# A change to a kernel

A Trainium2 kernel in raw Bass. Each change is traced through the code before it is run; then its result is given, and at the end why.

## The inputs

From the reference program:

~~~python
D_MODEL = 1024
BATCH = 1
SEQ = 256
DEPTH = 2
N_EVEN = (DEPTH + 1) // 2
N_ODD = DEPTH // 2
MLSTM_HEADS = 4
MLSTM_HEAD_DIM = 128
MLSTM_W = MLSTM_HEADS * MLSTM_HEAD_DIM
MLSTM_CHUNK = 128
CONV_K = 4
NSA_HEADS = 8
NSA_GROUPS = 2
NSA_HPG = NSA_HEADS // NSA_GROUPS
NSA_HEAD_DIM = 64
NSA_W = NSA_HEADS * NSA_HEAD_DIM
NSA_KV_W = NSA_GROUPS * NSA_HEAD_DIM
CMP_LEN = 32
CMP_STRIDE = 16
CMP_HIDDEN = 128
SEL_BLOCK = 64
SEL_TOPK = 16
WINDOW = 512
Q_BLOCK = 128
ROPE_THETA = 500000.0
ROPE_DIM = NSA_HEAD_DIM // 4
EVEN_MIX_W = MLSTM_W + NSA_W
MLSTM_SPLITS = (MLSTM_W,) * 5 + (MLSTM_HEADS, MLSTM_HEADS)
NSA_SPLITS = (NSA_W,) + (NSA_KV_W,) * 6 + (3 * NSA_HEADS, NSA_W)
MLSTM_COLS = sum(MLSTM_SPLITS)
NSA_COLS = sum(NSA_SPLITS)
EVEN_IN_COLS = MLSTM_COLS + NSA_COLS
HGRN_HEADS = 8
HGRN_HEAD_DIM = 128
HGRN_W = HGRN_HEADS * HGRN_HEAD_DIM
HGRN_CHUNK = 64
ODD_IN_COLS = 4 * HGRN_W
EPS = 1e-6
NEG = -1e30
DEPTH_2 = 1
N_META = 16
BLOCK = 128
HEAD_DIM = 64
D_FF = 2816
def setup_inputs(seed=0):
    out = dict(first_inputs(seed))
    for name, value in second_inputs(seed + 1).items():
        if name != "x":
            out[name + "_2"] = value
    return out
def setup_inputs(seed=0):
    import zlib
    import numpy as np
    out = dict(_drawn_inputs(seed))
    spreads = {}
    factors = {'mlstm_conv_b': 8.0,
     'mlstm_head_norm': 8.0,
     'nsa_q_norm': 8.0,
     'nsa_k_norm': 8.0,
     'cmp_k_pos': 8.0,
     'cmp_v_pos': 3.322,
     'hgrn_head_norm': 4.989,
     'ffn1_norm_2': 7.26,
     'mix_norm_2': 4.452,
     'rwkv_w_up_2': 4.806,
     'rwkv_k_k_2': 200.0,
     'rwkv_k_a_2': 3.846,
     'rwkv_lnx_w_2': 195.586,
     'rwkv_lnx_b_2': 194.794,
     'ffn2_norm_2': 27.916,
     'final_norm_2': 22.902}
    for name, (base, spread) in spreads.items():
        noise = np.random.default_rng([zlib.crc32(name.encode()), seed]).standard_normal(out[name].shape)
        drawn = base * np.exp(spread * noise) if base else spread * noise
        out[name] = __import__('jax').numpy.asarray(drawn.astype(out[name].dtype))
    for name, factor in factors.items():
        out[name] = (out[name] * factor).astype(out[name].dtype)
    return out
~~~

## The kernel

This version passes the check below. Parts that the changes do not touch are left out, as marked.

~~~python
from contextlib import ExitStack
import numpy as np
import concourse.bass as bass
from concourse import mybir
F32 = mybir.dt.float32
F32R = mybir.dt.float32r
BF16 = mybir.dt.bfloat16
U32 = mybir.dt.uint32
ALU = mybir.AluOpType
ACT = mybir.ActivationFunctionType
AX = mybir.AxisListType
P = 128
D = 1024
KT = D // P
T = 256
TM = 16
TT = T + TM
# ... lines 18 to 20 left out
NCMP = 15
FF = 2816
FT = FF // P
SLOTS = 4
# ... lines 25 to 31 stand in the diff
H_UNITS = 32
GU_UNITS = 2 * FT
DN_UNITS = FT
P_UNITS = 26
# ... lines 36 to 39 left out
U_H = U_EO + KT
U_HO = U_H + H_UNITS
U_F1 = U_HO + KT
U_P = U_F1 + GU_UNITS + DN_UNITS
U_PO = U_P + P_UNITS
U_F2 = U_PO + KT
N_UNITS = U_F2 + GU_UNITS + DN_UNITS
E_KC, E_NQK, E_VSW, E_QK, E_V, E_SMALL, E_OZ, E_NZ = 0, 2, 8, 10, 18, 22, 23, 31
# ... lines 48 to 56 left out
G_PO = G_P + P_UNITS
G_F2 = G_PO + KT
# ... lines 59 to 64 stand in the diff
    return U_E + j + (C_UNITS if j >= C_AFTER else 0)
def _offsets(parts):
    at, out = 0, {}
# ... lines 68 to 76 left out
    ("kpos", 16), ("vpos", 16)])
ROW, NROW = _offsets([("fbias", 4), ("vs", 128), ("vw", 128), ("v", 512), ("iv", 1024)])
# ... lines 79 to 85 stand in the diff
def constants():
    c = np.zeros((P, NCST), np.float32)
    def put(name, a):
        c[:a.shape[0], CST[name]:CST[name] + a.shape[1]] = a
    i = np.arange(P)
    row, col = i[:, None], i[None, :]
# ... lines 92 to 97 left out
    def rope(pos):
        half = 8
        inv = (500000.0 ** (-np.arange(half, dtype=np.float32) / np.float32(half))).astype(np.float32)
# ... lines 101 to 128 left out
    ok = (np.arange(NCMP)[None, None, :] * 16 + 31 <= (np.arange(2)[None, :, None] * P + i[:, None, None]))
    put("cok", ok.reshape(P, -1) * 1.0)
# ... lines 131 to 142 stand in the diff
    f = {k: np.asarray(v) for k, v in i.items()}
    ev_w, ev_b = f["ev_w_in"][0], f["ev_b_in"][0]
    nsa = 2568
    r = np.arange
    pair = [np.concatenate([r(64) + 64 * j, r(64) + 64 * (4 + j)]) for j in range(4)]
# ... lines 148 to 156 left out
    at = [0]
# ... lines 158 to 179 left out
    rows = np.concatenate([r(512)] + [512 + pair[j] for j in range(4)])
# ... lines 181 to 199 left out
    for name, key in (("ffn1", "ffn1_norm_2"), ("mix", "mix_norm_2"), ("ffn2", "ffn2_norm_2"), ("final", "final_norm_2"),
                      ("conv_b", "mlstm_conv_b"), ("mnorm", "mlstm_head_norm"), ("hnorm", "hgrn_head_norm"),
                      ("w0", "rwkv_w0_2"), ("a0", "rwkv_a0_2"), ("k_k", "rwkv_k_k_2"), ("k_a", "rwkv_k_a_2"),
                      ("r_k", "rwkv_r_k_2"), ("lnx_w", "rwkv_lnx_w_2"), ("lnx_b", "rwkv_lnx_b_2")):
# ... lines 204 to 223 left out
    row = np.zeros((1, NROW), np.float32)
# ... lines 225 to 238 left out
ONCE = {
# ... lines 240 to 246 left out
        "gn_rs"),
    "VectorE": (
# ... lines 249 to 254 stand in the diff
        return even_unit(g - G_E) + 1
    for g0, u0, n in ((G_EO, U_EO, KT), (G_H, U_H, H_UNITS), (G_HO, U_HO, KT),
# ... lines 257 to 262 left out
def program(nc, stream, vec_d, row_d, mat_d, cst_d, x_d, out_d):
    with ExitStack() as ctx:
        def sb(name, shape, dt=F32, at=ctx):
            return at.enter_context(nc.sbuf_tensor(name, shape, dt))
        sems = {}
        def S(name):
            for engine, names in ONCE.items():
                if name in names:
                    name = engine + "_once"
            if name not in sems:
                sems[name] = ctx.enter_context(nc.semaphore(name))
            return sems[name]
        def once(name):
            for names in ONCE.values():
                if name in names:
                    return S(name), names.index(name) + 1
# ... lines 279 to 295 left out
        rstd = sb("rstd", [P, TT])
        ps = ctx.enter_context(nc.psum_tensor("ps", [P, 8, 512], F32))
        b1 = ExitStack()
        row = sb("row", [P, NROW], at=b1)
# ... lines 300 to 363 left out
        pr = sb("pr", [P, 14, 1 + TT], at=mx)
        pA = sb("pA", [P, 4, TT], at=mx)
        pK = sb("pK", [P, 4, TT], at=mx)
        pT = sb("pT", [P, 4, TT], at=mx)
        yT = sb("yT", [P, 4, TT], at=mx)
        eL = sb("eL", [P, 4, 5], at=mx)
        state = sb("state", [P, 2, 4, 64], at=mx)
        AR = hT[:].rearrange("p (m w) t -> p m w t", w=2)
        BK = sq[:].rearrange("p (m w) t -> p m w t", w=2)
        att = ExitStack()
        pC = sb("pC", [P, 4, TT], at=att)
        pD = sb("pD", [P, 4, TT], at=att)
# ... lines 376 to 381 left out
        zp = sb("zp", [P, 3, 432], at=att)
# ... lines 383 to 401 stand in the diff
        def C(name, n=P, rows=P):
            at = CST[name]
            return cst[0:rows, at:at + n] if at < CST1 else cst1[0:rows, at - CST1:at - CST1 + n]
        def mid(ap, n):
            return ap.unsqueeze(1).broadcast_to([ap.shape[0], n, ap.shape[-1]])
        def end(ap, n):
            return ap.unsqueeze(2).broadcast_to([ap.shape[0], ap.shape[1], n])
        def in_order(eng, own):
            n = {}
            def step(ins, sem=own):
                key = next((e for e, names in ONCE.items() if sem in names), sem)
                n[key] = n.get(key, 0) + 1
                assert key == sem or once(sem)[1] == n[key], sem
                ins.then_inc(S(sem), 1)
                eng.wait_ge(S(sem), n[key])
# ... lines 417 to 419 left out
        def _(sp):
# ... lines 421 to 425 left out
            sp.dma_start(row[:], row_d.broadcast_to([P, NROW])).then_inc(S("consts_in"), 16)
# ... lines 427 to 430 left out
            with sp.Fori(1, rounds) as it:
                for s in range(SLOTS):
                    sp.wait_ge(S("w_split"), it * SLOTS + (s + 1 - SLOTS))
                    sp.dma_start(ring[:, s, :], stream[it * SLOTS + s]).then_inc(S(f"w_ready{s}"), 16)
            for u in range(rounds * SLOTS, N_UNITS):
                sp.wait_ge(S("w_split"), u - SLOTS + 1)
                sp.dma_start(ring[:, u % SLOTS, :], stream[u]).then_inc(S(f"w_ready{u % SLOTS}"), 16)
            sp.wait_ge(S("norm_h"), len(NORMS) * KT)
            sp.dma_start(out_d, hT[:, :, TM:TT]).then_inc(S("out_done"), 16)
            sp.wait_ge(S("out_done"), 16)
        @block.gpsimd
        def _(pool):
            def low(s, u):
                pool.wait_ge(S("w_high"), u + 1)
                nc.gpsimd.tensor_tensor(wlo[:, s, :], ring[:, s, :], whi[:, s, :].bitcast(F32),
                                        ALU.subtract).then_inc(S("w_split"), 1)
            def lows(u0, u1):
                r0, r1 = -(-u0 // SLOTS), u1 // SLOTS
                for u in range(u0, r0 * SLOTS):
                    low(u % SLOTS, u)
                if r1 > r0:
                    with pool.Fori(r0, r1) as it:
                        for s in range(SLOTS):
                            low(s, it * SLOTS + s)
                for u in range(r1 * SLOTS, u1):
                    low(u % SLOTS, u)
            def decays(lev):
# ... lines 458 to 463 left out
                if lev < 8:
                    nc.gpsimd.tensor_tensor(d, cv, cv[:, :, b - 1:b].broadcast_to([P, n, 2 * b]), ALU.subtract).then_inc(S("lev_d"), 1)
                else:
# ... lines 467 to 472 stand in the diff
            lows(U_H + H_IV + 6, U_HO)
            decays(2)
# ... lines 475 to 481 stand in the diff
                return nc.tensor.matmul(out, lhsT, rhs, start=start, stop=stop, skip_group_check=True)
# ... lines 483 to 510 left out
            def token_pair(u, g, ready):
# ... lines 512 to 515 left out
                for tt in range(2):
                    for k in range(KT):
                        pe.wait_ge(S(ready[0]), ready[1] + k + 1)
                        tok, at = slice(TM + tt * P, TM + tt * P + P), slice(k * P, (k + 1) * P)
# ... lines 520 to 572 left out
                    m = nc.tensor.transpose(ps[:, 5, tt * 32:tt * 32 + 32], smallT[0:32, tt * P:(tt + 1) * P], C("ident")[0:32, 0:32])
# ... lines 574 to 705 left out
                    feature_tile(u0 + m, g0 + m, t0, ("mix_split", nth * KT))
# ... lines 707 to 797 left out
                                m = nc.tensor.transpose(ps[:, 4 + tt, jj * P:(jj + 1) * P], sbv[:, jj, tt * P:(tt + 1) * P], C("ident"))
# ... lines 799 to 807 left out
            def sticks():
                pe.wait_ge(*once("a_th"))
                for h in range(11):
# ... lines 811 to 842 left out
                    if h >= 3:
# ... lines 844 to 846 left out
                        if r >= 2:
                            pe.wait_ge(S("sb_out"), r - 1)
                        mm(o[:, 0:272], sbvt[:, 0, r * 64:r * 64 + 64], A[:, 0:272], True, False)
                        mm(o[:, 128:272], sbvt[:, 1, r * 64:r * 64 + 64], A[:, 272:416], False, False)
                        mm(o[:, 256:272], sbvt[:, 2, r * 64:r * 64 + 64], A[:, 416:432], False, True).then_inc(S("sb_av"), 1)
# ... lines 852 to 956 stand in the diff
                pe.wait_ge(*once("bonus_in"))
# ... lines 958 to 990 left out
        def _(act):
            step, act_n = in_order(act, "act_step")
            def func(out, in_, f, sem="act_step", **kw):
                step(nc.scalar.activation(out, in_, f, **kw), sem)
# ... lines 995 to 1232 left out
            def sticks():
# ... lines 1234 to 1245 left out
                for h in range(12):
# ... lines 1247 to 1261 left out
                    if h >= 4:
                        r = h - 4
                        a = 64 * (r % 2)
                        act.wait_ge(S("sb_av"), r + 1)
                        func(mixT[a:a + 64, r // 2, :], ps[a:a + 64, 6 + r % 2, 0:TT], ACT.Copy, "sb_out")
# ... lines 1267 to 1294 stand in the diff
                nc.scalar.preload_act_table_set(LOG_EXP)
                func(pT[:], ps[:, 0:4, 0:TT], ACT.Ln, scale=1.0 / 64, bias=eps[:, 1:2])
# ... lines 1297 to 1315 left out
        def _(dve):
            step, dve_n = in_order(dve, "dve_step")
            def tt(out, a, b, op, sem="dve_step"):
                step(nc.vector.tensor_tensor(out, a, b, op), sem)
            def ts(out, a, s1, s2, op0, op1=None, sem="dve_step"):
                if op1 is None:
                    step(nc.vector.tensor_scalar(out, a, s1, s2, op0), sem)
                else:
                    step(nc.vector.tensor_scalar(out, a, s1, s2, op0, op1), sem)
            def stt(out, a, s, b, op0, op1, sem="dve_step"):
                step(nc.vector.scalar_tensor_tensor(out=out, in0=a, scalar=s, in1=b, op0=op0, op1=op1), sem)
# ... lines 1327 to 1352 left out
            def mix_split(k, c0):
                step(nc.vector.tensor_copy(aH[:, k, c0:TT], mixT[:, k, c0:TT]))
                tt(aL[:, k, c0:TT], mixT[:, k, c0:TT], aH[:, k, c0:TT].bitcast(F32), ALU.subtract, "mix_split")
# ... lines 1356 to 1361 left out
                step(nc.vector.tensor_copy(ident_bf[:], C("ident")), "setup")
# ... lines 1363 to 1626 left out
            def mixer_in():
# ... lines 1628 to 1636 left out
                for j in range(4):
                    ts(pK[:, j, :], k[:, j, :], V("k_k", j), None, ALU.mult, sem="kk_raw")
            def sticks():
                k = pr[:, 4:8, 1:1 + TT]
                flat = lambda t: t[:].rearrange("p a b -> p (a b)")
                def gates():
# ... lines 1643 to 1647 left out
                    ts(pT[:, 0:2, :], ps[:, 2:4, 0:TT], 1e-24, None, ALU.max, sem="kk_n2")
                def lengths():
                    dve.wait_ge(*once("kk_ss2"))
                    ts(pT[:, 2:4, :], ps[:, 2:4, 0:TT], 1e-24, None, ALU.max, sem="kk_n2b")
# ... lines 1652 to 1665 left out
                def rho():
                    dve.wait_ge(*once("e_c"))
                    step(nc.vector.tensor_copy(eL[:, :, 0:4], pT[:, :, RW_CHUNK - 1:4 * RW_CHUNK:RW_CHUNK]))
# ... lines 1669 to 1675 stand in the diff
                def kappa():
                    tt(BK[:, :, 1, :], k, pC[:], ALU.mult, "bk_ready")
                between = (gates, lengths, None, keys, scaled_keys, cumulative, exclusive, rho, alpha, beta, kappa)
                for h in range(11):
# ... lines 1680 to 1685 left out
                    if h < 8:
# ... lines 1687 to 1690 left out
                        tt(zp[:, h % 3, :], zl[:, h % 2, :], C("sbok", 432), ALU.mult, "sb_sp")
# ... lines 1692 to 1768 stand in the diff
                    stt(yT[:, j, :], ps[:, j, 0:TT], -1.0 / 64, yT[:, j, :], ALU.mult, ALU.add, "gn_d")
# ... lines 1770 to 1814 left out
~~~

## The check

Each version is built for the chip and then run in the instruction-level simulator with its race detector on. The run must end, and the outputs must be finite and agree with the reference within bounds. A version can fail by a data race, a semaphore race, a deadlock, NaN or inf, wrong values, a read of memory that it has not written, or a refusal by the build. The simulator fills memory that was never written with NaN and refuses most reads of bytes that still belong to an earlier tile. The race detector takes semaphore waits and drains, with what follows from them, as order. Queue order serves between TensorE's matmuls and transposes, except in the row-tile case below; on another engine it does not order a compute instruction's write after an earlier compute instruction's read, whatever the distance. It also counts as data races, when nothing orders them, two engines on one PSUM bank and 32-partition quadrant, reads included; two matmuls from different row tiles of one tiling mode into one bank and quadrant; and two Pool instructions in which different Q7 cores both read or both write the same 16 partitions, the cores being counted from each operand's start partition. A wait on an engine's compute instruction covers its earlier compute instructions. Most reads of SBUF or PSUM bytes last written under another tensor's name are refused, padding included.

## Change 1, to the kernel above

~~~diff
--- before.py
+++ after.py
@@ -25,7 +25,8 @@
 LEVELS = (1, 2, 4, 8, 16, 32, 64)
 RW_CHUNK = 64
 RW_CHUNKS = [(c, min(RW_CHUNK, TT - c)) for c in range(0, TT, RW_CHUNK)]
-TILES2 = [(0, 128), (128, 128), (256, 16)]
+RW_LEVELS = LEVELS[1:6]
+RW_GROUPS = ((0, 8), (8, 8), (16, 1))
 DECAY = float(np.exp(-0.5))
 E_UNITS = 35
 C_UNITS = 4
@@ -59,6 +60,8 @@
 OWNER = (E_OWNER + "v" * KT + H_OWNER + "v" * KT + "v" * (GU_UNITS + KT) + "a" * P_UNITS
          + "v" * KT + "v" * (GU_UNITS + KT))
 MM_BANKS = 4
+def chunk_bank(c):
+    return (2, 3, 6, 7)[c]
 def drained(owner, g):
     return OWNER[:g + 1].count(owner)
 def even_unit(j):
@@ -79,7 +82,7 @@
 MAT, NMAT = _offsets([("w2k", 64), ("w2v", 64), ("wup", 512), ("gup", 512)])
 CST, NCST = _offsets([
     ("ident", 128), ("ones", 128), ("blk", 128), ("ge", 128),
-    ("sbok", 432), ("rwmask", 512), ("rlev", 6 * 128), ("rlevt", 128), ("istack", 64),
+    ("sbok", 432), ("rwmask", 192), ("rwtail", 192), ("rlev", 6 * 64), ("rlevt", 64), ("istack", 64),
     ("le", 128), ("gt", 128), ("cos", 256), ("sin", 256), ("rot", 128), ("dup0", 128), ("dup1", 128),
     ("pick", 512), ("cosc", NCMP), ("sinc", NCMP), ("cneg", 2 * NCMP), ("cok", 2 * NCMP), ("hlev", 7 * 128)])
 CST1 = CST["le"]
@@ -131,12 +134,15 @@
     put("cneg", np.where(ok, 0.0, -BIG).reshape(P, -1))
     lev = [((row // (2 * b) == col // (2 * b)) & (row % (2 * b) < b) & (col % (2 * b) >= b)) for b in LEVELS]
     put("hlev", np.concatenate(lev, 1) * 1.0)
-    put("rlev", np.concatenate([m.T for m in lev[:6]], 1) * 1.0)
-    put("rlevt", lev[0] * 1.0)
     strict, incl = (row < col), (row <= col)
     put("sbok", np.concatenate([strict, np.ones((P, 144)), strict, np.ones((P, 16)), strict[:, :16]], 1) * 1.0)
-    same = row // RW_CHUNK == col // RW_CHUNK
-    put("rwmask", np.concatenate([strict & same, incl & same] * 2, 1) * 1.0)
+    inner, t = row % 64, col[:, :64]
+    for name, same in (("rwmask", 64), ("rwtail", TM)):
+        near = inner // same == t // same
+        put(name, np.concatenate([(inner <= t) & near, (inner < t) & near, (inner <= t) & near], 1) * 1.0)
+    part = [m[np.arange(P) % 64][:, :64] for m in lev[:6]]
+    put("rlev", np.concatenate([m[:64].T[np.arange(P) % 64] for m in part], 1) * 1.0)
+    put("rlevt", part[0] * 1.0)
     put("istack", (row % 64 == np.arange(64)[None, :]) * 1.0)
     return c
 def pack(i):
@@ -249,6 +255,12 @@
         "hx_x", "hx_arg", "gelu_ready", "kc_n", "logf", "kc_ready", "cmp_sub", "cmp_p", "lb_arg", "f_read",
         "q_ready", "kk_n2", "kk_n2b", "cum", "cum_x", "bonus_in", "g_in", "bonus_out"),
 }
+def groups_at(b):
+    return (0, 1, 2) if b < TM else (0, 1)
+def level_count(li, g):
+    return sum(len(groups_at(b)) for b in RW_LEVELS[:li]) + g + 1
+def last_level(g):
+    return max(li for li, b in enumerate(RW_LEVELS) if g in groups_at(b))
 NORMS = ("norm0", "norm1", "ffn1", "mix", "ffn2", "final")
 def used_by(g):
     if G_E <= g < G_E + E_UNITS:
@@ -383,19 +395,22 @@
         zA = sb("zA", [P, 2, 432], at=att)
         att.close()
         rw = ExitStack()
-        rA = sb("rA", [P, 8, 512], at=rw)
-        rN0 = sb("rN0", [P, 8, P], at=rw)
-        rG = sb("rG", [P, 8, P], at=rw)
-        rI = sb("rI", [P, 8, P], at=rw)
-        rN = sb("rN", [P, 2, 8, P], at=rw)
-        rX = sb("rX", [P, 8, P], at=rw)
-        rWA = sb("rWA", [P, 8, P], at=rw)
-        rUM = rX
-        tok = sb("tok", [P, 3, 512], at=rw)
-        phi = sb("phi", [P, 2, 4, 64], at=rw)
-        psi = sb("psi", [P, 2, 4, 64], at=rw)
-        rR = sb("rR", [P, 4, P], at=rw)
+        rA = sb("rA", [P, 17, 192], at=rw)
+        rN0 = sb("rN0", [P, 17, 64], at=rw)
+        rGI = sb("rGI", [P, 2, 17, 64], at=rw)
+        rN = sb("rN", [P, 2, 17, 64], at=rw)
+        rX = sb("rX", [P, 17, 64], at=rw)
+        rWA = sb("rWA", [P, 17, P], at=rw)
+        rUM = rWA
+        tokv = sb("tokv", [P, 17, 64], at=rw)
+        tokb = rN[:].rearrange("p w q t -> p (w q t)")[:, 0:2048].rearrange("p (w g) -> p w g", w=2)
+        phi = sb("phi", [P, 3, 4, 64], at=rw)
+        rR = rN0[:].rearrange("p q t -> p (q t)").rearrange("p (j t) -> p j t", j=4)
         rw.close()
+        tail = pT[:].rearrange("p a b -> p (a b)")
+        tailA = tail[:, 0:128].rearrange("p (w t) -> p w t", w=2)
+        tailB = tail[:, 128:256].rearrange("p (w t) -> p w t", w=2)
+        tailV = tail[:, 256:320]
         mx.close()
         def V(name, i=0):
             return vec[:, VEC[name] + i:VEC[name] + i + 1]
@@ -467,6 +482,20 @@
                     nc.gpsimd.tensor_tensor(d[:, :, 0:b], cv[:, :, 0:b], cv[:, :, b - 1:b].broadcast_to([P, n, b]),
                                             ALU.subtract).then_inc(S("lev_d"), 1)
                     nc.gpsimd.tensor_copy(d[:, :, b:], cv[:, :, b:]).then_inc(S("lev_d"), 1)
+            def inverse_starts():
+                one = C("istack", 64).unsqueeze(1).broadcast_to([P, 17, 64])
+                pool.wait_ge(S("bk_ready"), 2)
+                pool.wait_ge(S("sb_out"), 8)
+                for i in range(2):
+                    nc.gpsimd.tensor_copy(rGI[:, i], one).then_inc(S("r_fill"), 1)
+                for li in range(5):
+                    if li == 0:
+                        pool.wait_ge(S("r_n0"), 3)
+                    if li >= 2:
+                        pool.wait_ge(S("r_x"), level_count(li - 2, len(groups_at(RW_LEVELS[li - 2])) - 1))
+                    m = C("rlev", 6 * 64)[:, (li + 1) * 64:(li + 2) * 64]
+                    nc.gpsimd.tensor_tensor(rN[:, li % 2], rN0[:], m.unsqueeze(1).broadcast_to([P, 17, 64]),
+                                            ALU.mult).then_inc(S("r_n"), 1)
             lows(0, U_H + H_IV + 6)
             pool.wait_ge(*once("q_ready"))
             decays(1)
@@ -475,7 +504,9 @@
             lows(U_HO, U_HO + SLOTS)
             for lev in range(3, 9):
                 decays(lev)
-            lows(U_HO + SLOTS, N_UNITS)
+            lows(U_HO + SLOTS, U_PO + SLOTS)
+            inverse_starts()
+            lows(U_PO + SLOTS, N_UNITS)
         @block.tensor
         def _(pe):
             def mm(out, lhsT, rhs, start=True, stop=True):
@@ -852,105 +883,176 @@
             def rwkv():
                 pe.wait_ge(S("bk_ready"), 2)
                 pe.wait_ge(S("sb_out"), 8)
-                nth = [0]
-                for tau, (t0, n) in enumerate(TILES2):
-                    ar = lambda h: AR[64 * (h % 2):64 * (h % 2) + 64, h // 2, :, t0:t0 + n]
-                    bk = lambda h, w: BK[64 * (h % 2):64 * (h % 2) + 64, h // 2, w, t0:t0 + n]
-                    if tau:
-                        pe.wait_ge(S("y_done"), tau)
-                    for h in range(8):
-                        m = mm(ps[0:n, 6 + h % 2, (h // 2) * n:(h // 2 + 1) * n], ar(h)[:, 0, :], bk(h, 0))
+                halves = [slice(64 * i, 64 * i + 64) for i in range(2)]
+                whole = range(4)
+                def ar(a, j, c, w):
+                    return AR[halves[a], j, w, 64 * c:64 * c + 64]
+                def bk(a, j, c, w):
+                    return BK[halves[a], j, w, 64 * c:64 * c + 64]
+                for p in range(2):
+                    for j in whole:
+                        for e in range(2):
+                            for a in range(2):
+                                at = p * 256 + j * 64
+                                m = mm(ps[halves[e], 6 + a, at:at + 64], ar(a, j, 2 * p + e, 0), bk(a, j, 2 * p + e, 0))
                     m.then_inc(S("r_ab"), 1)
-                    for h in range(8):
-                        b = h % 6
-                        if h >= 6:
-                            pe.wait_ge(S("r_mask"), 8 * tau + h - 5)
-                        o = ps[0:n, b, 0:4 * n].rearrange("p (k w t) -> p k w t", k=2, w=2)
-                        mm(o[:, 0], bk(h, 0), ar(h))
-                        mm(o[:, 1], bk(h, 1), ar(h)).then_inc(S("r_mats"), 1)
-                    for w in range(4):
-                        b = 2 + w
-                        pe.wait_ge(S("r_mask"), 8 * tau + b + 1)
-                        for j in range(4):
-                            src = (AR[:, j, 0, t0:t0 + n], BK[:, j, 0, t0:t0 + n], BK[:, j, 1, t0:t0 + n],
-                                   pr[:, 8 + j, 1 + t0:1 + t0 + n])[w]
-                            m = nc.tensor.transpose(ps[0:n, b, j * P:(j + 1) * P], src, C("ident"))
-                        m.then_inc(S("r_tok"), 1)
-                    pe.wait_ge(S("r_tokc"), 4 * tau + 4)
-                    pe.wait_ge(S("r_mask"), 8 * tau + 8)
-                    for h in range(8):
-                        q = (h % 2) * 4 + h // 2
-                        m = mm(ps[0:n, 6, h * 64:h * 64 + 64], rA[0:n, q, 2 * n:3 * n], tok[0:n, 2, h * 64:h * 64 + 64])
+                for i, (p, a) in enumerate(((0, 0), (0, 1), (1, 0), (1, 1))):
+                    b = (0, 2, 4, 0)[i]
+                    if i == 3:
+                        pe.wait_ge(S("r_mask"), 1)
+                    for j in whole:
+                        for w in range(2):
+                            for e in range(2):
+                                c, at = 2 * p + e, (j % 2) * 256 + w * 128
+                                m = mm(ps[halves[e], b + j // 2, at:at + 128].rearrange("p (w t) -> p w t", w=2), bk(a, j, c, w),
+                                       AR[halves[a], j, :, 64 * c:64 * c + 64])
+                    m.then_inc(S("r_mats"), 1)
+                pe.wait_ge(S("r_mask"), 2)
+                pe.wait_ge(S("r_tail"), 2)
+                for a in range(2):
+                    mm(ps[halves[a], 2, 256:320], tailA[halves[a], 0, :], tailB[halves[a], 0, :])
+                    for w in range(2):
+                        m = mm(ps[halves[a], 2, w * 128:w * 128 + 128], tailB[halves[a], w, :],
+                               tailA[halves[a], :, :].rearrange("p w t -> p (w t)"))
+                m.then_inc(S("r_mats"), 1)
+                def turned(b, src):
+                    for j in whole:
+                        m = nc.tensor.transpose(ps[:, b, j * P:(j + 1) * P], src(j), C("ident"))
+                    return m
+                def alpha(p):
+                    return lambda j: AR[:, j, 0, p * P:(p + 1) * P]
+                def value(p):
+                    return lambda j: pr[:, 8 + j, 1 + p * P:1 + (p + 1) * P]
+                def key(p, w):
+                    return lambda j: BK[:, j, w, p * P:(p + 1) * P]
+                turned(3, alpha(0)).then_inc(S("r_tok"), 1)
+                turned(5, value(0)).then_inc(S("r_tok"), 1)
+                pe.wait_ge(S("r_mask"), 3)
+                turned(4, alpha(1)).then_inc(S("r_tok"), 1)
+                pe.wait_ge(S("r_n0"), 2)
+                turned(6, value(1)).then_inc(S("r_tok"), 1)
+                for a in range(2):
+                    mm(ps[halves[a], 7, 0:64], tailA[halves[a], 0, :], C("istack", 64)[halves[a], :])
+                    m = mm(ps[halves[a], 7, 64:128], tailV[halves[a], :], C("istack", 64)[halves[a], :])
+                m.then_inc(S("r_tok"), 1)
+                heads = [(q, 2 * (q % 4) + q // 4) for q in range(8)]
+                for g, b in ((0, 3), (1, 4)):
+                    pe.wait_ge(S("r_mask"), 2 * g + 2)
+                    pe.wait_ge(S("r_tokc"), (2, 4)[g])
+                    for q, h in heads:
+                        for e in range(2):
+                            m = mm(ps[halves[e], b, h * 64:h * 64 + 64], rA[halves[e], 8 * g + q, 64:128], tokv[halves[e], 8 * g + h, :])
                     m.then_inc(S("r_w"), 1)
-                    levels = [b for b in LEVELS[1:6] if b < n]
-                    for lev in levels:
-                        i = nth[0]
-                        nth[0] += 2
-                        for half in range(2):
-                            pe.wait_ge(S("r_n"), i // 2 + 1)
-                            if lev != levels[0]:
-                                pe.wait_ge(S("r_g"), 2 * (i + half) - 3)
-                            for k in range(4):
-                                q = 4 * half + k
-                                m = mm(ps[0:n, half, k * n:(k + 1) * n], rN[0:n, i // 2 % 2, q, 0:n], rG[0:n, q, 0:n])
-                            m.then_inc(S("r_x"), 1)
-                        for half in range(2):
-                            pe.wait_ge(S("r_xc"), i + half + 1)
-                            if lev != levels[0]:
-                                pe.wait_ge(S("r_g"), 2 * (i + half) - 2)
-                            for k in range(4):
-                                q = 4 * half + k
-                                m = mm(ps[0:n, 2 + half, k * n:(k + 1) * n], rI[0:n, q, 0:n], rX[0:n, q, 0:n])
-                            if lev != levels[-1]:
-                                for k in range(4):
-                                    q = 4 * half + k
-                                    m = mm(ps[0:n, 4 + half, k * n:(k + 1) * n], rX[0:n, q, 0:n], rI[0:n, q, 0:n])
-                            m.then_inc(S("r_d"), 1)
-                    pe.wait_ge(S("r_wc"), tau + 1)
-                    pe.wait_ge(S("r_g"), 2 * nth[0])
-                    for h in range(8):
-                        q = (h % 2) * 4 + h // 2
-                        m = mm(ps[0:n, h // 4, (h % 4) * P:(h % 4 + 1) * P], rG[0:n, q, 0:n], rWA[0:n, h, :])
+                pe.wait_ge(S("r_mask"), 5)
+                pe.wait_ge(S("r_tokc"), 5)
+                for a in range(2):
+                    m = mm(ps[halves[a], 5, 0:64], rA[halves[a], 16, 64:128], tokv[halves[a], 16, :])
+                m.then_inc(S("r_w"), 1)
+                for li, b in enumerate(RW_LEVELS):
+                    pe.wait_ge(S("r_n"), li + 1)
+                    for g in groups_at(b):
+                        if li:
+                            pe.wait_ge(S("r_g"), level_count(li - 1, g))
+                        else:
+                            pe.wait_ge(S("r_i"), g + 1)
+                        q0, n = RW_GROUPS[g]
+                        for q in range(n):
+                            for e in range(2):
+                                m = mm(ps[halves[e], (0, 1, 7)[g], q * 64:q * 64 + 64], rN[halves[e], li % 2, q0 + q, :],
+                                       rGI[halves[e], 0, q0 + q, :])
+                        m.then_inc(S("r_x"), 1)
+                    for g in groups_at(b):
+                        pe.wait_ge(S("r_xc"), level_count(li, g))
+                        q0, n = RW_GROUPS[g]
+                        for i in range(2 if li != last_level(g) else 1):
+                            for q in range(n):
+                                for e in range(2):
+                                    out = ps[halves[e], 7, 64 + 64 * i:128 + 64 * i] if g == 2 else \
+                                        ps[halves[e], 2 + 2 * g + i, q * 64:q * 64 + 64]
+                                    x, inv = rX[halves[e], q0 + q, :], rGI[halves[e], 1, q0 + q, :]
+                                    m = mm(out, x, inv) if i else mm(out, inv, x)
+                        m.then_inc(S("r_d"), 1)
+                pe.wait_ge(S("r_wc"), 3)
+                for g, b in ((0, 0), (1, 4)):
+                    pe.wait_ge(S("r_g"), level_count(last_level(g), g))
+                    for q, h in heads:
+                        for e in range(2):
+                            m = mm(ps[halves[e], b + h // 4, (h % 4) * P:(h % 4 + 1) * P], rGI[halves[e], 0, 8 * g + q, :],
+                                   rWA[halves[e], 8 * g + h, :])
                     m.then_inc(S("r_u"), 1)
-                    pe.wait_ge(S("r_uc"), tau + 1)
-                    for h in range(8):
-                        q, a = (h % 2) * 4 + h // 2, 64 * (h % 2)
-                        col = slice((h // 2) * n, (h // 2 + 1) * n)
-                        mm(ps[a:a + 64, 2, col], rUM[0:n, h, 64:128], rA[0:n, q, n:2 * n])
-                        mm(ps[a:a + 64, 3, col], rUM[0:n, h, 0:64], rA[0:n, q, n:2 * n], True, False)
-                        m = mm(ps[a:a + 64, 3, col], tok[0:n, 2, h * 64:h * 64 + 64], rA[0:n, q, 3 * n:4 * n], False, True)
+                for a in range(2):
+                    m = mm(ps[halves[a], 7, 0:P], rGI[halves[a], 0, 16, :], rWA[halves[a], 16, :])
+                m.then_inc(S("r_u"), 1)
+                turned(2, key(0, 0)).then_inc(S("r_tok"), 1)
+                turned(3, key(0, 1)).then_inc(S("r_tok"), 1)
+                turned(6, key(1, 0)).then_inc(S("r_tok"), 1)
+                pe.wait_ge(S("r_tokb"), 1)
+                turned(2, key(1, 1)).then_inc(S("r_tok"), 1)
+                for c in range(4):
+                    p, e = c // 2, c % 2
+                    if e == 0:
+                        pe.wait_ge(S("r_tokb"), (4, 4)[p])
+                        pe.wait_ge(S("r_uc"), (1, 3)[p])
+                    b = chunk_bank(c)
+                    for j in whole:
+                        for a in range(2):
+                            hh, h = slice((2 * j + a) * 64, (2 * j + a) * 64 + 64), 8 * p + 2 * j + a
+                            k0, k1 = [tokb[halves[e], w, p * 512:(p + 1) * 512][:, hh] for w in range(2)]
+                            if c:
+                                mm(ps[halves[a], b, j * 64:j * 64 + 64], rUM[halves[e], h, 64:128], k0, j == 0, True)
+                            o = ps[halves[a], b, 256 + j * 64:256 + j * 64 + 64]
+                            mm(o, k0, rUM[halves[e], h, 0:64], j == 0 and not c, False)
+                            m = mm(o, k1, tokv[halves[e], h, :], False, True)
+                    m.then_inc(S("r_phi"), 1)
+                def outputs(p):
+                    pe.wait_ge(S("r_uc"), p + 1)
+                    for j in whole:
+                        for e in range(2):
+                            for a in range(2):
+                                h, q, b = 8 * p + 2 * j + a, 8 * p + 4 * a + j, 4 * p + e
+                                mm(ps[halves[a], b, j * 64:j * 64 + 64], rUM[halves[e], h, 64:128], rA[halves[e], q, 0:64], j == 0, True)
+                                o = ps[halves[a], b, 256 + j * 64:256 + j * 64 + 64]
+                                mm(o, rUM[halves[e], h, 0:64], rA[halves[e], q, 0:64], False, False)
+                                m = mm(o, tokv[halves[e], h, :], rA[halves[e], q, 128:192], False, True)
                     m.then_inc(S("r_y0"), 1)
-                    chunks = [c for c, (s, _) in enumerate(RW_CHUNKS) if t0 <= s < t0 + n]
-                    if tau < 2:
-                        for c in chunks:
-                            rows = slice(64 * (c % 2), 64 * (c % 2) + 64)
-                            for h in range(8):
-                                a, hh = 64 * (h % 2), slice(h * 64, h * 64 + 64)
-                                o = slice((h // 2) * 64, (h // 2 + 1) * 64)
-                                mm(ps[a:a + 64, 4 + c % 2, o], rUM[rows, h, 64:128], tok[rows, 0, hh])
-                                o = slice(256 + (h // 2) * 64, 256 + (h // 2 + 1) * 64)
-                                mm(ps[a:a + 64, 4 + c % 2, o], tok[rows, 0, hh], rUM[rows, h, 0:64], True, False)
-                                m = mm(ps[a:a + 64, 4 + c % 2, o], tok[rows, 1, hh], tok[rows, 2, hh], False, True)
-                            m.then_inc(S("r_phi"), 1)
-                    for c in chunks:
-                        cols = RW_CHUNKS[c]
-                        if c >= 1:
-                            pe.wait_ge(S("r_state"), c)
-                            pe.wait_ge(S("r_r"), tau + 1)
-                            for h in range(8):
-                                a = 64 * (h % 2)
-                                o = (h // 2) * n + cols[0] - t0
-                                m = mm(ps[a:a + 64, 6 + h % 2, o:o + cols[1]], state[a:a + 64, c % 2, h // 2, :],
-                                       rR[a:a + 64, h // 2, cols[0] - t0:cols[0] - t0 + cols[1]])
-                            m.then_inc(S("r_ys"), 1)
-                            if c < 4:
-                                pe.wait_ge(S("r_phic"), c + 1)
-                                for h in range(8):
-                                    a = 64 * (h % 2)
-                                    m = mm(ps[a:a + 64, h % 2, (h // 2) * 64:(h // 2 + 1) * 64],
-                                           phi[a:a + 64, c % 2, h // 2, :], state[a:a + 64, c % 2, h // 2, :])
-                                m.then_inc(S("r_s"), 1)
-                pe.wait_ge(S("y_done"), 3)
+                def tail_outputs():
+                    pe.wait_ge(S("r_uc"), 3)
+                    pe.wait_ge(S("r_r"), 1)
+                    pe.wait_ge(S("r_y0c"), 1)
+                    for a in range(2):
+                        mm(ps[halves[a], 0, 0:64], rUM[halves[a], 16, 64:128], rA[halves[a], 16, 0:64])
+                        mm(ps[halves[a], 0, 64:128], rUM[halves[a], 16, 0:64], rA[halves[a], 16, 0:64], False, False)
+                        m = mm(ps[halves[a], 0, 64:128], tokv[halves[a], 16, :], rA[halves[a], 16, 128:192], False, True)
+                    m.then_inc(S("r_y0"), 1)
+                def carried(c):
+                    start, n = RW_CHUNKS[c]
+                    pe.wait_ge(S("r_r"), (1, 1, 2, 2, 3)[c])
+                    pe.wait_ge(S("r_y0c"), (1, 1, 2, 2, 3)[c])
+                    for j in whole:
+                        for a in range(2):
+                            m = mm(ps[halves[a], (0, 1, 5, 4, 0)[c], j * n:(j + 1) * n], state[halves[a], c % 2, j, :],
+                                   rR[halves[a], j, start:start + n])
+                    m.then_inc(S("r_ys"), 1)
+                def advanced(c):
+                    pe.wait_ge(S("r_state"), c)
+                    pe.wait_ge(S("r_phic"), c)
+                    for j in whole:
+                        for a in range(2):
+                            m = mm(ps[halves[a], chunk_bank(c), 256 + j * 64:256 + j * 64 + 64], phi[halves[a], c - 1, j, :],
+                                   state[halves[a], c % 2, j, :], False, True)
+                    m.then_inc(S("r_s"), 1)
+                outputs(0)
+                advanced(1)
+                outputs(1)
+                carried(1)
+                advanced(2)
+                tail_outputs()
+                carried(2)
+                advanced(3)
+                carried(3)
+                pe.wait_ge(S("r_state"), 4)
+                carried(4)
+                pe.wait_ge(S("y_done"), 1)
                 for j in range(4):
                     m = mm(ps[:, j, 0:TT], C("blk"), yT[:, j, :])
                 m.then_inc(S("gn_mean"), 1)
@@ -1267,28 +1369,44 @@
                     if h in between:
                         between[h]()
             def rwkv():
-                nth = [0]
-                for tau, (t0, n) in enumerate(TILES2):
-                    for w in range(4):
-                        act.wait_ge(S("r_tok"), 4 * tau + w + 1)
-                        src = ps[0:n, 2 + w, :]
-                        if w == 0:
-                            func(rWA[0:n, :, 64:128], src.rearrange("p (h j) -> p h j", j=64), ACT.Copy, "r_tokc")
-                        else:
-                            func(tok[0:n, w - 1, :], src, ACT.Copy, "r_tokc")
-                    act.wait_ge(S("r_w"), tau + 1)
-                    func(rWA[0:n, :, 0:64], ps[0:n, 6, :].rearrange("p (h j) -> p h j", j=64), ACT.Copy, "r_wc")
-                    for _ in [b for b in LEVELS[1:6] if b < n]:
-                        for q in range(2):
-                            nth[0] += 1
-                            act.wait_ge(S("r_x"), nth[0])
-                            func(rX[0:n, 4 * q:4 * q + 4, 0:n], ps[0:n, q, 0:4 * n].rearrange("p (q t) -> p q t", q=4), ACT.Copy, "r_xc")
-                    act.wait_ge(S("r_u"), tau + 1)
-                    for q in range(2):
-                        func(rUM[0:n, 4 * q:4 * q + 4, :], ps[0:n, q, :].rearrange("p (q t) -> p q t", q=4), ACT.Copy,
-                             "r_uc" if q else "act_step", scale=-1.0)
-                    act.wait_ge(S("r_y0"), tau + 1)
-                    func(yT[:, :, t0:t0 + n], ps[:, 3, 0:4 * n].rearrange("p (q t) -> p q t", q=4), ACT.Copy, "r_y0c")
+                pair = lambda p: slice(8 * p, 8 * p + 8)
+                by_head = lambda b: ps[:, b, :].rearrange("p (h j) -> p h j", j=64)
+                for p in range(2):
+                    act.wait_ge(S("r_ab"), p + 1)
+                    func(rN0[:, pair(p), :], ps[:, 6:8, p * 256:(p + 1) * 256].rearrange("p a (j t) -> p a j t", j=4), ACT.Copy, "r_n0")
+                act.wait_ge(S("r_mats"), 5)
+                func(rN0[:, 16, :], ps[:, 2, 256:320], ACT.Copy, "r_n0")
+                for i, (out, b) in enumerate(((rWA[:, pair(0), 64:128], 3), (tokv[:, pair(0), :], 5),
+                                              (rWA[:, pair(1), 64:128], 4), (tokv[:, pair(1), :], 6))):
+                    act.wait_ge(S("r_tok"), i + 1)
+                    func(out, by_head(b), ACT.Copy, "r_tokc")
+                act.wait_ge(S("r_tok"), 5)
+                func(rWA[:, 16, 64:128], ps[:, 7, 0:64], ACT.Copy)
+                func(tokv[:, 16, :], ps[:, 7, 64:128], ACT.Copy, "r_tokc")
+                for g, b in ((0, 3), (1, 4)):
+                    act.wait_ge(S("r_w"), g + 1)
+                    func(rWA[:, pair(g), 0:64], by_head(b), ACT.Copy, "r_wc")
+                act.wait_ge(S("r_w"), 3)
+                func(rWA[:, 16, 0:64], ps[:, 5, 0:64], ACT.Copy, "r_wc")
+                for li, b in enumerate(RW_LEVELS):
+                    for g in groups_at(b):
+                        q0, n = RW_GROUPS[g]
+                        act.wait_ge(S("r_x"), level_count(li, g))
+                        func(rX[:, q0:q0 + n, :], ps[:, (0, 1, 7)[g], 0:64 * n].rearrange("p (q t) -> p q t", q=n), ACT.Copy, "r_xc")
+                for g, b in ((0, 0), (1, 4)):
+                    act.wait_ge(S("r_u"), g + 1)
+                    func(rUM[:, pair(g), :].rearrange("p (b h) t -> p b h t", b=2),
+                         ps[:, b:b + 2, :].rearrange("p b (h t) -> p b h t", h=4), ACT.Copy, "r_uc")
+                act.wait_ge(S("r_u"), 3)
+                func(rUM[:, 16, :], ps[:, 7, 0:P], ACT.Copy, "r_uc")
+                for p in range(2):
+                    act.wait_ge(S("r_y0"), p + 1)
+                    for e in range(2):
+                        at = 128 * p + 64 * e
+                        func(yT[:, :, at:at + 64], ps[:, 4 * p + e, 256:512].rearrange("p (j t) -> p j t", j=4), ACT.Copy,
+                             "r_y0c" if e else "act_step")
+                act.wait_ge(S("r_y0"), 3)
+                func(yT[:, :, 256:TT], ps[:, 0, 64:128].rearrange("p (j t) -> p j t", j=4), ACT.Copy, "r_y0c")
                 act.wait_ge(S("gn_d"), 4)
                 func(pT[:], yT[:], ACT.Square, "gn_sq")
                 act.wait_ge(*once("gn_var"))
@@ -1669,7 +1787,7 @@
                     tt(AR[:, :, 1, :], pr[:, 0:4, 1:1 + TT], pT[:], ALU.mult)
                 def alpha():
                     dve.wait_ge(*once("e_cx"))
-                    tt(AR[:, :, 0, :], pK[:], pD[:], ALU.mult)
+                    stt(AR[:, :, 0, :], pK[:], -1.0, pD[:], ALU.mult, ALU.mult)
                 def beta():
                     dve.wait_ge(*once("e_nc"))
                     tt(BK[:, :, 0, :], pA[:], pC[:], ALU.mult, "bk_ready")
@@ -1692,77 +1810,72 @@
                     if between[h] and h != 1:
                         between[h]()
             def rwkv():
-                dve.wait_ge(S("sb_out"), 8)
-                for k in range(4):
-                    mix_split(k, 0)
-                for j in range(4):
-                    ts(pK[:, j, :], pr[:, j, 1:1 + TT], V("r_k", j), None, ALU.mult)
-                tt(pK[:], pK[:], pr[:, 4:8, 1:1 + TT], ALU.mult, "bonus_in")
-                dve.wait_ge(*once("g_th"))
-                ts(pr[:, 13, 1:1 + TT], pr[:, 13, 1:1 + TT], 0.5, 0.5, ALU.mult, ALU.add, "g_in")
-                nth = [0]
-                for tau, (t0, n) in enumerate(TILES2):
-                    q8 = lambda ap: mid(ap, 8)
-                    part = lambda t: t[0:n, :, 0:n]
-                    rl = lambda j: C("rlev", 6 * P)[0:n, j * P:j * P + n]
-                    dve.wait_ge(S("r_ab"), tau + 1)
-                    for q in range(2):
-                        step(nc.vector.tensor_copy(rN0[0:n, 4 * q:4 * q + 4, 0:n], ps[0:n, 6 + q, 0:4 * n].rearrange("p (q t) -> p q t", q=4)))
-                    mask = C("rwmask", 512)[0:n].rearrange("p (k t) -> p k t", k=4)[:, :, 0:n]
-                    for h in range(8):
-                        dve.wait_ge(S("r_mats"), 8 * tau + h + 1)
-                        q = (h % 2) * 4 + h // 2
-                        tt(rA[0:n, q, 0:4 * n].rearrange("p (k t) -> p k t", k=4),
-                           ps[0:n, h % 6, 0:4 * n].rearrange("p (k t) -> p k t", k=4), mask, ALU.mult, "r_mask")
-                    tt(part(rG), rA[0:n, :, 0:n], q8(C("rlevt")[0:n, 0:n]), ALU.mult)
-                    tt(part(rG), q8(C("ident")[0:n, 0:n]), part(rG), ALU.subtract)
-                    tt(part(rI), part(rN0), q8(rl(0)), ALU.mult)
-                    tt(part(rI), q8(C("ident")[0:n, 0:n]), part(rI), ALU.subtract)
-                    levels = [j for j in range(1, 6) if LEVELS[j] < n]
-                    def level_part(j):
-                        nth[0] += 1
-                        tt(rN[0:n, (nth[0] - 1) % 2, :, 0:n], part(rN0), q8(rl(j)), ALU.mult, "r_n")
-                    level_part(levels[0])
-                    for j in levels:
-                        i = 2 * nth[0] - 2
-                        if j != levels[-1]:
-                            level_part(j + 1)
-                        for q in range(2):
-                            dve.wait_ge(S("r_d"), i + q + 1)
-                            for dst, b in ((rG, 2), (rI, 4)):
-                                if b == 4 and j == levels[-1]:
-                                    dve.sem_inc(S("r_g"), 1)
-                                    dve_n["r_g"] += 1
-                                    continue
-                                d = dst[0:n, 4 * q:4 * q + 4, 0:n]
-                                tt(d, d, ps[0:n, b + q, 0:4 * n].rearrange("p (q t) -> p q t", q=4), ALU.subtract, "r_g")
-                    dve.wait_ge(S("r_y0"), tau + 1)
-                    tt(rR[:, :, 0:n], ps[:, 2, 0:4 * n].rearrange("p (q t) -> p q t", q=4), AR[:, :, 1, t0:t0 + n], ALU.add, "r_r")
-                    dve.wait_ge(S("r_y0c"), tau + 1)
-                    if tau < 2:
-                        for c in (2 * tau, 2 * tau + 1):
-                            dve.wait_ge(S("r_phi"), c + 1)
-                            v = ps[:, 4 + c % 2, :].rearrange("p (w q i) -> p w q i", w=2, q=4)
-                            tt(psi[:, c % 2], v[:, 1], end(eL[:, :, c], 64), ALU.mult)
-                            tt(phi[:, c % 2], v[:, 0], mid(C("istack", 64), 4), ALU.add, "r_phic")
-                    for c in [c for c, (s, _) in enumerate(RW_CHUNKS) if t0 <= s < t0 + n]:
-                        start, width = RW_CHUNKS[c]
-                        if c >= 1:
-                            dve.wait_ge(S("r_ys"), c)
-                            for a in range(2):
-                                rows = slice(64 * a, 64 * a + 64)
-                                o = ps[rows, 6 + a, 0:4 * n].rearrange("p (q t) -> p q t", q=4)[:, :, start - t0:start - t0 + width]
-                                tt(yT[rows, :, start:start + width], yT[rows, :, start:start + width], o, ALU.add)
-                        if c == 0:
-                            step(nc.vector.tensor_copy(state[:, 1], psi[:, 0]), "r_state")
-                        elif c < 4:
-                            dve.wait_ge(S("r_s"), c)
-                            for a in range(2):
-                                rows = slice(64 * a, 64 * a + 64)
-                                s = state[rows, (c + 1) % 2]
-                                tt(s, ps[rows, a, 0:256].rearrange("p (q i) -> p q i", q=4), end(eL[rows, :, c], 64), ALU.mult)
-                            tt(state[:, (c + 1) % 2], state[:, (c + 1) % 2], psi[:, c % 2], ALU.add, "r_state")
-                    step(nc.vector.memset(rstd[:, 0:1], 0.0), "y_done")
+                def late(li):
+                    if li < 4:
+                        if li == 0:
+                            dve.wait_ge(S("sb_out"), 8)
+                        mix_split(li, 0)
+                        ts(pK[:, li, :], pr[:, li, 1:1 + TT], V("r_k", li), None, ALU.mult)
+                        tt(pK[:, li, :], pK[:, li, :], pr[:, 4 + li, 1:1 + TT], ALU.mult, "bonus_in" if li == 3 else "dve_step")
+                    else:
+                        dve.wait_ge(*once("g_th"))
+                        ts(pr[:, 13, 1:1 + TT], pr[:, 13, 1:1 + TT], 0.5, 0.5, ALU.mult, ALU.add, "g_in")
+                for w in range(2):
+                    step(nc.vector.tensor_copy(tailA[:, w, :].rearrange("p (j t) -> p j t", j=4), AR[:, :, w, 256:TT]))
+                    step(nc.vector.tensor_copy(tailB[:, w, :].rearrange("p (j t) -> p j t", j=4), BK[:, :, w, 256:TT]), "r_tail")
+                step(nc.vector.tensor_copy(tailV[:].rearrange("p (j t) -> p j t", j=4), pr[:, 8:12, 1 + 256:1 + TT]))
+                first = C("rlevt", 64).bitcast(U32)
+                second = C("rlev", 6 * 64)[:, 0:64].bitcast(U32)
+                dve.wait_ge(S("r_fill"), 2)
+                for i, (q0, b) in enumerate(((0, 0), (4, 2), (8, 4), (12, 0))):
+                    dve.wait_ge(S("r_mats"), i + 1)
+                    src = ps[:, b:b + 2, :].rearrange("p b (j w) -> p (b j) w", w=256)
+                    step(nc.vector.copy_predicated(rGI[:, 0, q0:q0 + 4, :], mid(first, 4), src[:, :, 0:64]))
+                    tt(rA[:, q0:q0 + 4, :], src[:, :, 64:256], mid(C("rwmask", 192), 4), ALU.mult, "r_mask")
+                dve.wait_ge(S("r_mats"), 5)
+                step(nc.vector.copy_predicated(rGI[:, 0, 16, :], first, ps[:, 2, 0:64]))
+                tt(rA[:, 16, :], ps[:, 2, 64:256], C("rwtail", 192), ALU.mult, "r_mask")
+                for g, (q0, n) in enumerate(RW_GROUPS):
+                    dve.wait_ge(S("r_n0"), g + 1)
+                    step(nc.vector.copy_predicated(rGI[:, 1, q0:q0 + n, :], mid(second, n), rN0[:, q0:q0 + n, :]), "r_i")
+                for li, b in enumerate(RW_LEVELS):
+                    for g in groups_at(b):
+                        q0, n = RW_GROUPS[g]
+                        dve.wait_ge(S("r_d"), level_count(li, g))
+                        k = 2 if li != last_level(g) else 1
+                        src = ps[:, 7, 64:64 + 64 * k].rearrange("p (i q t) -> p i q t", i=k, q=1) if g == 2 else \
+                            ps[:, 2 + 2 * g:2 + 2 * g + k, :].rearrange("p i (q t) -> p i q t", t=64)
+                        tt(rGI[:, 0:k, q0:q0 + n, :], rGI[:, 0:k, q0:q0 + n, :], src, ALU.add, "r_g")
+                    late(li)
+                for i, (p, w, b) in enumerate(((0, 0, 2), (0, 1, 3), (1, 0, 6), (1, 1, 2))):
+                    dve.wait_ge(S("r_tok"), 6 + i)
+                    step(nc.vector.tensor_copy(tokb[:, w, p * 512:(p + 1) * 512], ps[:, b, :]), "r_tokb")
+                quarter = lambda b, at, n=64: ps[:, b, at:at + 4 * n].rearrange("p (q i) -> p q i", q=4)
+                decay = lambda c: end(eL[:, :, c], 64)
+                dve.wait_ge(S("r_phi"), 1)
+                tt(state[:, 1], quarter(chunk_bank(0), 256), decay(0), ALU.mult, "r_state")
+                for c in range(1, 4):
+                    dve.wait_ge(S("r_phi"), c + 1)
+                    tt(phi[:, c - 1], quarter(chunk_bank(c), 0), mid(C("istack", 64), 4), ALU.add, "r_phic")
+                def queries(p):
+                    dve.wait_ge(S("r_y0"), p + 1)
+                    for e in range(2):
+                        at = 128 * p + 64 * e
+                        tt(rR[:, :, at:at + 64], quarter(4 * p + e, 0), AR[:, :, 1, at:at + 64], ALU.add, "r_r" if e else "dve_step")
+                def next_state(c):
+                    dve.wait_ge(S("r_s"), c)
+                    tt(state[:, (c + 1) % 2], quarter(chunk_bank(c), 256), decay(c), ALU.mult, "r_state")
+                queries(0)
+                next_state(1)
+                queries(1)
+                next_state(2)
+                dve.wait_ge(S("r_y0"), 3)
+                tt(rR[:, :, 256:TT], quarter(0, 0, TM), AR[:, :, 1, 256:TT], ALU.add, "r_r")
+                next_state(3)
+                for c in range(1, 5):
+                    at, n = RW_CHUNKS[c]
+                    dve.wait_ge(S("r_ys"), c)
+                    tt(yT[:, :, at:at + n], yT[:, :, at:at + n], quarter((0, 1, 5, 4, 0)[c], 0, n), ALU.add, "y_done" if c == 4 else "dve_step")
                 for j in range(4):
                     if j == 0:
                         dve.wait_ge(*once("gn_mean"))
~~~

### Trace

1. The diff, in order.
   - `TILES2` goes; `RW_LEVELS` = (2,4,8,16,32) and `RW_GROUPS` arrive.
   - `chunk_bank` gives banks 2,3,6,7.
   - Masks change: `rwmask`/`rwtail` at 192 columns, `rlev` 6*64, `rlevt` 64.
   - Helpers `groups_at`, `level_count` and `last_level` are added.
   - SBUF: `rA`, `rN0`, `rGI`, `rN`, `rX`, `rWA`, `tokv`, `phi`. `tokb` views rN, `rR` views rN0, `tail*` view pT.
   - Pool: `inverse_starts` uses `r_fill` and `r_n`, between two `lows`.
   - PE: `rwkv` is rewritten on all eight banks, with `r_ab`, `r_mats`, `r_tok`, `r_w`, `r_x`, `r_d`, `r_u`, `r_phi`, `r_y0`, `r_ys`, `r_s`.
   - ACT: copies raising `r_n0`, `r_tokc`, `r_wc`, `r_xc`, `r_uc`, `r_y0c`.
   - DVE: `alpha` is negated; `rwkv` raises `r_tail`, `r_mask`, `r_i`, `r_g`, `r_tokb`, `r_state`, `r_phic`, `r_r`, `y_done`.

2. Space. The old rw area was 16384+4096*3+8192+4096*2+6144+2048*3 = 57344 bytes. The new one is 13056+4352+8704+8704+4352+8704+4352+3072 = 55296. The constants shrink too. Views: rR needs 4*272 = 1088 = 17*64 elements; tokb needs 2048 of 2176. Both fit.

3. Mask meaning. `bk` times `AR[:, j, :, ...]` yields (w, t): `bk` 0 gives alpha then query, `bk` 1 gives alpha then query. The first 64 columns go to `copy_predicated`; columns 64:256 become rA as (incl, strict, incl). Later reads use 0:64 for beta-query, 64:128 for kappa-alpha, 128:192 for kappa-query. These agree. The sign moved into alpha turns the subtractions into `ALU.add`, and the -1.0 scale on rUM is gone.

4. Counts. RW_LEVELS below 16 are 2, 4, 8, so each has three groups; 16 and 32 have two. `level_count` totals 13, and `last_level` is 4,4,2. PE, ACT and DVE all loop over the same groups, so r_x, r_xc, r_d and r_g match. For r_n, Pool makes five, and its wait at li=2 is level_count(0,2)=3 on r_x, which covers every read of slot 0. No cycle: PE's level li needs r_n li+1, and r_x of li-2 comes earlier.

5. Row tiles. Could the first matmuls mix row tiles in one bank? In `r_ab`, operand rows are `halves[a]` and the bank is `6 + a`, so each bank sees one row tile. In `r_mats`, each (p, a) owns a bank pair: 0/1, 2/3, 4/5, then 0/1 again. The reuse is behind `pe.wait_ge(S("r_mask"), 1)`. The tail in bank 2 sends `halves[a]` to `halves[a]`, which are separate quadrants, behind `r_mask` 2.

6. The mats drain on DVE, by hand:
   - i=0 waits r_mats 1, reads banks 0,1, r_mask becomes 1.
   - i=1 waits r_mats 2, reads banks 2,3, r_mask becomes 2.
   - i=2 waits r_mats 3, reads `ps[:, 4:6]`, r_mask becomes 3.
   - i=3 reads banks 0,1, r_mask becomes 4.
   - The tail reads bank 2, r_mask becomes 5.

   Both the predicated copy and the multiply read PSUM, and only the multiply raises r_mask.

7. The PE transposes that follow. Before them PE has waited on r_mask 2 and r_tail 2. `turned(3, alpha(0))` overwrites bank 3, whose reads end at r_mask 2, so it closes. Next comes `turned(5, value(0)).then_inc(S("r_tok"), 1)`. Who still holds bank 5? For i=2, `b = (0, 2, 4, 0)[i]` is 4 and the output bank is `b + j // 2`, so j=2,3 land in bank 5. DVE reads that bank after r_mask 2, in the i=2 `copy_predicated` and `tt`, and releases it with r_mask 3. The line `pe.wait_ge(S("r_mask"), 3)` stands after `turned(5, ...)`, before `turned(4, alpha(1))`.

8. Does another path order it? r_tail's increments precede every mats read on DVE. Waits on `bk_ready` and `sb_out` are earlier still. r_mask 2 covers only DVE instructions up to i=1. Between the r_mats 3 increment and `turned(5)`, PE waits on nothing else. So the transpose write to bank 5, all four quadrants, is unordered with two DVE reads of the same columns. The Trainium skill's PSUM page says such a TensorE write and VectorE read on one bank and quadrant collide in hardware with nothing arbitrating. If the transposes land first, values for q=10,11 are also lost.

9. Other transposes. Bank 4 follows r_mask 3. Bank 6 follows r_n0 2, which ends both ACT reads of banks 6,7. Bank 7 follows the same wait. The r_w outputs in banks 3 and 4 wait on r_tokc 2 and 4, and the tail in bank 5 waits on r_mask 5 and r_tokc 5.

10. Levels and state. r_x uses banks 0,1,7: r_mask 5 covers the reads of 0 and 1, r_tokc 5 covers 7. r_d uses 2,3 and 4,5, and its r_xc waits follow ACT's r_wc copies of banks 3,4,5 in ACT order. Keys go to banks 2,3,6 after r_u, with bank 2 reused after r_tokb 1. The chunk products wait on r_tokb 4. In `advanced`, start=False adds to columns whose bits were set by the phi group and not cleared since, because no later matmul starts in banks 3,6,7.

11. Aliases. tokb overwrites rN only after r_tok 6, which follows the last rN matmuls. rR overwrites rN0 after r_y0 1, and the Pool reads of rN0 precede through r_n, r_x and the PE. Initialisation: rGI is filled whole by Pool before r_fill 2, and every row of rA and tokv is written since halves 0 and 1 are both produced.

12. Forecast. The bank 5 overwrite is missing its order on every schedule, and it comes early in `rwkv`, before any value derived from it can reach an output. Nothing found stops the build or the run earlier. Conditional wrong values from the same place rank below it. A race report is expected.

Verdict before the run: it fails with a data race (chance of passing: 4 in 100).

### Result

The version failed with a data race.

~~~text
PsumBankConflict: PSUM bank conflict (core 0): Activation READ(ps) and the earlier PE WRITE(ps) both use PSUM bank 6, partitions 0-31, and nothing orders them: the earlier instruction is PE instruction #4874 and engine Activation is only synchronized with PE instructions through #4861.
Prior Instruction I-5897 :  PE Matmult out=[dt.float32@ps_set+3520:[[4096, 64], [1, 64]]] in=[dt.float32@sq_set+1760:[[2176, 64], [1, 64]], dt.float32@hT_set+1760:[[2176, 64], [1, 64]]] start_tensor_calc=True stop_tensor_calc=True tile_size=(64, 64) tile_position=(0, 0) 
Current Instruction I-9777 : ACT Activation wait:S[r_ab]>=1 out=[dt.float32@rN0_set:[[1088, 128], [1, 512]]] in=[dt.float32@ps_set+3072:[[4096, 128], [512, 2], [1, 256]], 0, 1, 0] func=ActivationFunctionType.Copy  update:S[r_n0]++1
~~~

## Trying a fix

ACT's copy waits for `r_ab` 1, so it knows PE only through #4861; PE #4874 writes bank 6 at 3520 = 6*512 + 448, which is p=1, j=3, e=0. PE runs both p halves into `6 + a` without a wait, while `act.wait_ge(S("r_ab"), p + 1)` starts reading after the first: disjoint columns, same bank and quadrants. ACT must wait for 2; waiting there leaves PE's order alone. The same slip stands elsewhere. Step 7's bank 5 needs `r_mask` 3 before `turned(5, ...)`. After `r_mats` 5 ACT and DVE both read bank 2; ACT should follow `r_mask` 5. After each `r_y0` count both read banks 0/1, 4/5 and 0; DVE should follow `r_y0c`, which already implies `r_y0`.

~~~diff
--- before.py
+++ after.py
@@ -927,6 +927,6 @@
                     return lambda j: BK[:, j, w, p * P:(p + 1) * P]
                 turned(3, alpha(0)).then_inc(S("r_tok"), 1)
+                pe.wait_ge(S("r_mask"), 3)
                 turned(5, value(0)).then_inc(S("r_tok"), 1)
-                pe.wait_ge(S("r_mask"), 3)
                 turned(4, alpha(1)).then_inc(S("r_tok"), 1)
                 pe.wait_ge(S("r_n0"), 2)
@@ -1373,7 +1373,7 @@
                 by_head = lambda b: ps[:, b, :].rearrange("p (h j) -> p h j", j=64)
                 for p in range(2):
-                    act.wait_ge(S("r_ab"), p + 1)
+                    act.wait_ge(S("r_ab"), 2)
                     func(rN0[:, pair(p), :], ps[:, 6:8, p * 256:(p + 1) * 256].rearrange("p a (j t) -> p a j t", j=4), ACT.Copy, "r_n0")
-                act.wait_ge(S("r_mats"), 5)
+                act.wait_ge(S("r_mask"), 5)
                 func(rN0[:, 16, :], ps[:, 2, 256:320], ACT.Copy, "r_n0")
                 for i, (out, b) in enumerate(((rWA[:, pair(0), 64:128], 3), (tokv[:, pair(0), :], 5),
@@ -1859,5 +1859,5 @@
                     tt(phi[:, c - 1], quarter(chunk_bank(c), 0), mid(C("istack", 64), 4), ALU.add, "r_phic")
                 def queries(p):
-                    dve.wait_ge(S("r_y0"), p + 1)
+                    dve.wait_ge(S("r_y0c"), p + 1)
                     for e in range(2):
                         at = 128 * p + 64 * e
@@ -1870,5 +1870,5 @@
                 queries(1)
                 next_state(2)
-                dve.wait_ge(S("r_y0"), 3)
+                dve.wait_ge(S("r_y0c"), 3)
                 tt(rR[:, :, 256:TT], quarter(0, 0, TM), AR[:, :, 1, 256:TT], ALU.add, "r_r")
                 next_state(3)
~~~

Each patched wait puts the second user of a bank behind the first. No cycle appears: PE raises `r_ab` 2 unaided, `r_mask` 5 needs neither `r_n0` nor `r_tokc`, and ACT raises `r_y0c` from `r_y0` without a later DVE result. Every waited count is reached. The main risk is a further fault behind these, in left-out lines such as the split of weights that Pool needs before `r_fill`, or in the values. A pass is likelier than not. Chance of passing: 77 in 100.

The patched version passed the check.

The run confirms that the patched version passes, not that each edit was needed: none was tested alone, and it was not run on a chip. The patch cures the fault. It gives up the overlap of ACT's first copy with PE's p=1 matmuls, and of DVE's reads with ACT's after `r_y0`. "ACT must wait for 2" is too strong: PE could instead hold the p=1 matmuls until `r_n0` 1.

## Why change 1 failed

The rule that decides stands in the check's text and in the Trainium skill's PSUM page: two engines are kept apart by bank and 32-partition quadrant, not by bytes. Before the change PE raised `r_ab` once per tile, after all eight heads, and did not issue the next tile's batch into those banks until `y_done`. The same tile's `r_w` matmuls, which also write bank 6, waited for the tile's last `r_mask`, which DVE raises after its copies of both banks. So the reader never met a second batch.

The same rule covers the other mended places, two reads included. Before the change DVE and ACT read different banks after `r_y0`, 2 and 3, and each transpose waited for the `r_mask` count of its own bank.

A chip would be exposed too. The skill's measurements show that a TensorE write against a ScalarE read on one bank and quadrant raises `PSUM_COLLISION`, and colliding readers mostly get wrong data, when the two streams overlap in time. This kernel on a chip: not run.

The trace in hindsight. A data race was forecast rightly, but for another place: steps 7 and 8 chose bank 5, while the message names bank 6. Step 10's list of the `r_d` banks is incomplete: group 2 goes to bank 7.

Step 5 decided the miss: it tested `r_ab` only for row tiles and did not set ACT's `p + 1` wait against the p=1 writes.

The bank 5 fault of steps 7 and 8 also stands in the code, though no run reported it; the patched version puts the `r_mask` 3 wait before `turned(5, value(0))`.

Step 10 also passed over ACT and DVE both reading bank `4 * p + e` after the same `r_y0`. Step 6 likewise named only DVE's reads of bank 2 after `r_mats` 5, while ACT reads `ps[:, 2, 256:320]` after the same count. The patched version orders both pairs, but no run showed either as a report of its own.

To carry over. When a batch of matmuls is split into two increments within one PSUM bank and 32-partition quadrant, check that a reader released by the first increment cannot overlap the second batch's writes, even at other columns. Compare every engine pair per bank and quadrant, not only row tiles.
